# A change to a kernel

A Trainium2 kernel in raw Bass. Each change is traced through the code before it is run; then its result is given, and at the end why.

## The inputs

From the reference program:

~~~python
D_MODEL = 2048
BATCH = 1
SEQ = 256
DEPTH = 1
CHUNK = 64
N_META = 16
Q_BLOCK = 128
EPS = 1e-6
D_SSM = D_MODEL // 2
SSM_GROUP = 16
N_SSM_GROUPS = D_SSM // SSM_GROUP
SSM_STATE = 64
DT_MIN = 1e-3
DT_MAX = 1e-1
MLA_HEADS = 8
QK_NOPE = 128
QK_ROPE = 64
V_HEAD = 128
Q_LORA = 512
KV_LORA = 256
D_ATTN = MLA_HEADS * V_HEAD
ROPE_BASE = 10000.0
D_MIX = D_SSM + D_ATTN
D_IN = D_SSM + Q_LORA + KV_LORA + QK_ROPE
D_FF = 5504
CONV_W = 3
_first_inputs = first_inputs
_narrow_inputs = first_inputs
DEPTH_2 = 2
HEAD_DIM = 128
N_MIXERS = 4
HEADS_PER_MIXER = D_MODEL // HEAD_DIM // N_MIXERS
GROUP_WIDTH = HEADS_PER_MIXER * HEAD_DIM
MIX_WIDTH = N_MIXERS * GROUP_WIDTH
ROPE_THETA = 500000.0
ROPE_FRACTION = 4
NSA_KV_WIDTH = HEAD_DIM
NSA_CMP_BLOCK = 32
NSA_CMP_STRIDE = 16
NSA_CMP_HIDDEN = 256
NSA_SLC_BLOCK = 64
NSA_TOPK = 16
NSA_LOCAL_BLOCKS = 2
NSA_WINDOW = 512
DIFF_QK_DIM = HEAD_DIM // 2
D_FF_2 = 5632
CONV_WIDTH = 3
NEG_INF = -1e30
FORCE_SCORE = 1e9
def setup_inputs(seed=0):
    out = dict(first_inputs(seed))
    for name, value in second_inputs(seed + 1).items():
        if name != "x":
            out[name + "_2"] = value
    return out
def setup_inputs(seed=0):
    import zlib
    import numpy as np
    out = dict(_drawn_inputs(seed))
    spreads = {}
    factors = {'lam_re': 3.229,
     'norm_mix_pre_2': 8.0,
     'norm_mix_post_2': 8.0,
     'norm_mlp_pre_2': 8.0,
     'norm_mlp_post_2': 8.0,
     'nsa_pe_k_2': 8.0,
     'nsa_pe_v_2': 8.0,
     'nsa_cmp_k1_2': 8.0,
     'nsa_cmp_k2_2': 8.0,
     'nsa_cmp_v1_2': 8.0,
     'nsa_cmp_v2_2': 7.11,
     'fox_forget_bias_2': 8.0,
     'diff_lambda_2': 8.0,
     'diff_norm_2': 64.0,
     'mlp_conv_b_2': 28.234}
    for name, (base, spread) in spreads.items():
        noise = np.random.default_rng([zlib.crc32(name.encode()), seed]).standard_normal(out[name].shape)
        drawn = base * np.exp(spread * noise) if base else spread * noise
        out[name] = jnp.asarray(drawn.astype(out[name].dtype))
    for name, factor in factors.items():
        out[name] = (out[name] * factor).astype(out[name].dtype)
    return out
~~~

## The kernel

This version passes the check below. Parts that the changes do not touch are left out, as marked.

~~~python
import math
from contextlib import ExitStack
import concourse.bass as bass
import numpy as np
from concourse import mybir
F32 = mybir.dt.float32
F32R = mybir.dt.float32r
ALU = mybir.AluOpType
ACT = mybir.ActivationFunctionType
P = 128
D = 2048
DC = D // P
TILE = 2048
RAW = 4
EPS = 1e-6
NEG = -1e30
META, SEQ = 16, 256
T1 = META + SEQ
# ... lines 19 to 25 left out
J1 = T1 // 4
ANGLES = (1, 2, 3, 4, 8, 16, 32, 64, 128, 256)
SPANS = [(j, 2 ** j, 0, min(2 ** j, J1 - 2 ** j)) for j in range(7)]
LATE_SPANS = [*SPANS[:3], SPANS[6], *SPANS[3:5], (5, 32, 0, 16), (5, 48, 16, 16)]
# ... lines 30 to 35 stand in the diff
PASSES2 = (16, 14, 14)
LAYERS = 2
SCALE2 = 128 ** -0.5
SCALE_DIFF = 64 ** -0.5
NCMP = 15
CMPW = 16
TILES1 = dict(w_in=15, q_b=3, kv_b=2, glu=4, w_out=16)
N1 = sum(TILES1.values()) + 2 * sum(PASSES1) + DC * len(PASSES1)
# ... lines 44 to 47 left out
    def put(kind, k, halves, wide=TILE):
        nonlocal slots
        at = [slots + h for h in range(halves)]
# ... lines 51 to 63 left out
    for kind in "dcb":
# ... lines 65 to 86 left out
    at = 0
# ... lines 88 to 96 left out
def front_plan():
    uses, banks = {}, 0
    for name, count, each in (("in", 15, 1), ("sums", 1, 1), ("q_b", 1, 4), ("sums", 1, 1), ("q_b", 2, 4), ("k_b", 1, 8), ("rstd_t", 1, 1),
                              ("rope", 1, 5), ("v_b", 1, 6)):
        first = sum(1 for n, _ in uses if n == name)
        for k in range(first, first + count):
            uses[name, k] = banks
            banks += each
    return uses, banks
USE0, USES0 = front_plan()
# ... lines 107 to 113 stand in the diff
            banks += each
    at = 0
    for p, np_ in enumerate(PASSES1):
        for kind, ks, wide in (("up", range(2 * at, 2 * (at + np_)), TILE), ("dn", range(DC * p, DC * (p + 1)), np_ * P)):
# ... lines 118 to 123 left out
PLAN1, USE1, USES1 = back_plan()
# ... lines 125 to 132 left out
V1 = {}
# ... lines 134 to 136 left out
    V1[_name] = _at
    _at += _n
NV1 = _at
# ... lines 140 to 174 left out
        self.issued = 0
        self.serial = 0
        self.stopped = False
    def at(self, name, shape, offset, dtype=F32):
        self.serial += 1
        return self.nc.alloc_sbuf_tensor_at(f"{name}_{self.serial}", shape, dtype, offset=self.base + offset)
R_RAW = 0
R_WHI = R_RAW + RAW * TILE * 4
R_X = R_WHI + RAW * TILE * 4
CH = T1 * 4
R_XN = R_X + 16 * CH
R_F = R_XN + 32 * CH
R_Y = R_F + 32 * CH
R_C = R_Y + 16 * CH
R_C_SIZE = NC2 * 4 + 64
R_V = R_C + (R_C_SIZE + 31) // 32 * 32
R_S = R_V + (max(NV1, NV2) * 4 + 31) // 32 * 32
R_END = 212864
def build(nc, ins, outs, dbg=None, upto=None):
    ctx = ExitStack()
    with ctx:
        b = Builder(nc, ctx)
        assert R_S + 24000 < R_END, (R_S, R_END)
        sem = lambda n: ctx.enter_context(nc.semaphore(n))
        w_loaded = [sem(f"w_loaded{s}") for s in range(RAW)]
        w_hi = sem("w_hi")
        w_lo = sem("w_lo")
        w_used = sem("w_used")
        bank_free = sem("bank_free")
        stream_sems = [*w_loaded, w_hi, w_lo, w_used, bank_free]
        raw = b.at("raw", [P, RAW, TILE], R_RAW)
        whi = b.at("whi", [P, RAW, TILE], R_WHI, F32R)
        wlo = b.at("wlo", [P, RAW, TILE], R_RAW, F32R)
        eps = b.at("eps", [P, 1], R_END - 64)
        unused = b.at("unused", [P, 1], R_END - 32)
        G = [ctx.enter_context(nc.psum_tensor(f"gemm{s}", [P, 512], F32)) for s in range(RAW)]
        A = [ctx.enter_context(nc.psum_tensor(f"att{s}", [P, 512], F32)) for s in range(4)]
        stream = ins["stream"]
        class Phase:
# ... lines 214 to 220 left out
            def sem(self, name):
                s = nc.alloc_semaphore(f"{self.name}_{name}")
                self.sems.append(s)
                return s
# ... lines 225 to 240 left out
        v1 = b.at("vec1", [P, NV1], R_V)
        u1 = b.at("u", [P, 16, T1], R_Y)
        cur = {"c": c1, "map": C1}
        def cst(name, n):
            at = cur["map"][name]
            return c0[:, at:at + n] if at < HEAD else cur["c"][:, at - HEAD:at - HEAD + n]
        NB = TILES1["w_in"] + TILES1["q_b"] + TILES1["kv_b"]
        UB = USES0
# ... lines 249 to 261 left out
        PT = b.at("probs_t", [P, 2, 3 * 128], R_XN + 5 * CH)
        st = b.at("stats", [P, 4, 4], R_XN + 5 * CH + 4096)
        vv = b.at("values", [P, 3, 1024], R_S)
# ... lines 265 to 313 left out
        def rotations(eng, h, tmp, part, level, spans, first=0, last=len(SPANS)):
# ... lines 315 to 318 left out
            for i in range(first, last):
# ... lines 320 to 324 left out
                eng.tensor_tensor(tmp[:, 1, :, 0:w], sin[:, :, o:o + w], turn(0, j, h, w), ALU.mult).then_inc(part, 1)
                eng.wait_ge(part, i + 1)
                eng.tensor_tensor(cos[:, :, k:k + w], cos[:, :, k:k + w], tmp[:, 0, :, 0:w], ALU.subtract)
# ... lines 328 to 333 stand in the diff
                 "s5_in", "v_in", "c_in", "c_rest", "s5_rest", "eps_set", "dt_done", "decay", "mag_done", "angles_done", "sines",
                 "step", "powers", "early_to", "early_part", "zeroed", "late_to", "late_part", "d_in", "x_paired", "c_neg", "dec_done", "c_part", "c_done",
                 "bparted", "x_done"))
            (x_high, x_low, x_squared, x_summed, rooted, inverted, l_squared, l_added, l_summed, l_high, l_low, made, by_cos,
             swapped, by_sin) = (ph.sem(k) for k in (
                 "x_high", "x_low", "x_squared", "x_summed", "rooted", "inverted", "l_squared", "l_added", "l_summed", "l_high",
                 "l_low", "made", "by_cos", "swapped", "by_sin"))
            (b_part, b_done, e_made, e_kept, b_turned, b_kept, shifted, t_done, v_turned, v_kept, ub_turned, ub_kept, fed, parts,
             turned_, scan, read, vp_kept, y_turned, y_done, y_copied) = (ph.sem(k) for k in (
                 "b_part", "b_done", "e_made", "e_kept", "b_turned", "b_kept", "shifted", "t_done", "v_turned", "v_kept",
# ... lines 344 to 349 stand in the diff
            gain = lambda name, c: v1[:, V1[name] + c:V1[name] + c + 1]
            ident = lambda k: cst("ident", 128)[0:k, 0:k]
            pair = lambda c: slice(4 * c, 4 * c + 4)
            half = lambda g: slice(64 * g, 64 * g + 64)
            @ph.block.sync
            def _(sp):
                clear_old(sp)
                def load(n):
                    if n >= RAW:
                        sp.wait_ge(w_used, n - (RAW - 1))
                    wide = TILE if n < NB else PLAN1[n - NB][2]
                    sp.dma_start(raw[:, slot(n), 0:wide], ins["stream"][n][:, 0:wide]).then_inc(w_loaded[slot(n)], 16)
# ... lines 362 to 365 left out
                sp.dma_start(v1[:, :], ins["vec1"]).then_inc(v_in, 16)
# ... lines 367 to 371 left out
                load(1)
                load_x(2)
                load_x(3)
                load(2)
                sp.dma_start(braw[:, :, :, :], ins["s5"][:, 96:96 + 1024].rearrange("p (a q c) -> p a q c", a=2, c=16)).then_inc(s5_rest, 16)
                sp.dma_start(craw[:, :, :, :], ins["s5"][:, 1120:1120 + 1024].rearrange("p (a q c) -> p a q c", a=2, c=16)).then_inc(s5_rest, 16)
                load(3)
                sp.wait_ge(x_summed, 8)
                sp.dma_start(dm[:, :], ins["s5"][:, 2144:2144 + 512]).then_inc(d_in, 16)
# ... lines 381 to 390 stand in the diff
                pool.memset(xs[:, :, :, :, 0:1], 0.0).then_inc(zeroed, 1)
                pool.memset(dec[:, :, 0:1], 0.0).then_inc(zeroed, 1)
                pool.memset(tz[:, :, :, :], 0.0).then_inc(zeroed, 1)
# ... lines 394 to 407 left out
                def c_powers(c):
# ... lines 409 to 415 left out
                    if c >= 2:
                        pool.wait_ge(read, c - 1)
                    for part, (x, y, op) in enumerate(((pr, pi, ALU.add), (pi, pr, ALU.subtract))):
# ... lines 419 to 424 left out
                        pool.wait_ge(c_part, 2 * c + part + 1)
# ... lines 426 to 430 left out
                        pool.wait_ge(c_done, 2 * c + part + 1)
# ... lines 432 to 465 left out
            def _(pe):
                def step3(out, lh, ll, rh, rl, start, stop):
                    pe.matmul(out, lh, rh, start=start, stop=False)
                    pe.matmul(out, lh, rl, start=False, stop=False)
                    return pe.matmul(out, ll, rh, start=False, stop=stop)
# ... lines 471 to 641 left out
                for j in range(6):
# ... lines 643 to 651 left out
                    m.then_inc(made, 1)
                pe.wait_ge(made, 26)
                pe.sem_inc(w_used, 1)
# ... lines 655 to 666 left out
                def turn_p(u):
                    h, i = units[u]
                    nq = QT1[i][1]
                    if u == 0:
                        pe.wait_ge(vp_kept, 7)
# ... lines 672 to 675 left out
                    for j, (k0, n, _) in enumerate(key_tiles[i]):
                        m = pe.transpose(A[2 + u % 2][0:n, j * 128:j * 128 + nq], Pr[0:nq, u % 3, k0:k0 + n], ident(nq))
                    m.then_inc(p_turned, 1)
                def value(u):
                    h, i = units[u]
                    nq = QT1[i][1]
                    pe.wait_ge(copied, u + 1)
                    if u == 0:
                        pe.wait_ge(bank_free, UB)
# ... lines 685 to 693 stand in the diff
                        scores(s)
                    if 2 <= s < U + 2:
                        turn_p(s - 2)
                    if s >= 3:
# ... lines 698 to 703 stand in the diff
                    act.wait_ge(w_loaded[slot(n)], 16 * (n // RAW + 1))
                    if n >= RAW:
                        act.wait_ge(w_used, n - (RAW - 1))
                    wide = TILE if n < NB else PLAN1[n - NB][2]
                    act.copy(whi[:, slot(n), 0:wide], raw[:, slot(n), 0:wide]).then_inc(w_hi, 1)
                def root(std, bank_, dim):
                    act.activation(std, bank_[:, 0:T1], ACT.Sqrt, bias=eps[:, 0:1], scale=1.0 / dim).then_inc(rooted, 1)
                def keep_b(c):
                    for part in range(2):
                        act.wait_ge(b_turned, 2 * c + part + 1)
                        if c >= 1:
                            act.wait_ge(fed, c)
                        act.activation(wbt[:, part, :, :].rearrange("p q k -> p (q k)"), A[part][:, :], ACT.Copy).then_inc(b_kept, 1)
                def keep_t(c):
# ... lines 718 to 720 left out
                    if c >= 2:
                        act.wait_ge(read, c - 1)
# ... lines 723 to 726 left out
                def keep_v(c):
# ... lines 728 to 730 left out
                    act.activation(vt[0:J1, :, :, :], A[3][0:J1, :].rearrange("p (k g c) -> p g k c", k=4, g=8), ACT.Copy).then_inc(v_kept, 1)
                def keep_ub(c):
                    act.wait_ge(ub_turned, c + 1)
                    if c >= 2:
                        act.wait_ge(read, c - 1)
                    act.activation(ub[c % 2][:, :], A[3][:, 0:BLK], ACT.Copy).then_inc(ub_kept, 1)
                def keep_vp(c):
                    act.wait_ge(read, c + 1)
                    if c >= 1:
                        act.wait_ge(y_turned, c)
                    act.activation(vp[0:J1, :, :].rearrange("p s (g c) -> p s g c", g=8),
                                   (G if c == 7 else A)[2][0:J1, :].rearrange("p (g s c) -> p s g c", g=8, s=4), ACT.Copy).then_inc(vp_kept, 1)
                def finish(c):
                    act.wait_ge(y_turned, c + 1)
                    act.activation(u1[:, c, :].rearrange("p (j s) -> p s j", s=4), A[3][:, 0:BLK].rearrange("p (s j) -> p s j", s=4),
                                   ACT.Gelu_apprx_tanh).then_inc(y_done, 1)
# ... lines 747 to 760 left out
                def latent(c):
                    act.activation(qah[:, c, :] if c < 4 else kvh[:, c - 4, :], lat[:, 1 + c, :], ACT.Copy,
                                   scale=gain("q_a", c) if c < 4 else gain("kv_a", c - 4)).then_inc(l_high, 1)
# ... lines 764 to 785 left out
                for n in range(NB):
# ... lines 787 to 789 left out
                    if 1 <= i < 5:
# ... lines 791 to 793 left out
                        act.activation(sql[:, min(i, 2) - 1, :], lat[:, i, :], ACT.Square).then_inc(l_squared, 1)
                    if n == 14:
# ... lines 796 to 800 left out
                        for e in range(2):
                            act.activation(sql[:, e, :], lat[:, 5 + e, :], ACT.Square).then_inc(l_squared, 1)
# ... lines 803 to 809 left out
                def weigh(u):
                    h, i = units[u]
                    nq, nk = QT1[i][1], KEYS1[i]
# ... lines 813 to 815 left out
                    act.activation(Pr[0:nq, u % 3, 0:nk], Sm[0:nq, u % 2, 0:nk], ACT.Exp, bias=st[0:nq, 1, u % 4:u % 4 + 1],
                                   accum_out=st[0:nq, 2, u % 4:u % 4 + 1]).then_inc(expd, 1)
                def copy_turned(u):
                    h, i = units[u]
                    nq = QT1[i][1]
                    act.wait_ge(p_turned, u + 1)
                    if u >= 2:
                        act.wait_ge(valued, u - 1)
                    for n, at, w in ((80, 0, 80),) if i == 0 else ((128, 0, 128), (80, 128, 128)) if i == 1 else (
# ... lines 825 to 830 stand in the diff
                    if 2 <= s < U + 2:
# ... lines 832 to 837 stand in the diff
                def link(m):
                    count[0] += 1
                    m.then_inc(step, 1)
                    dve.wait_ge(step, count[0])
                def lo(n):
                    wide = TILE if n < NB else PLAN1[n - NB][2]
                    dve.wait_ge(w_hi, n + 1)
                    dve.tensor_tensor(wlo[:, slot(n), 0:wide], raw[:, slot(n), 0:wide], whi[:, slot(n), 0:wide].bitcast(F32),
                                      ALU.subtract).then_inc(w_lo, 1)
# ... lines 847 to 963 left out
                def low(dst, src, gain_, high):
                    return dve.scalar_tensor_tensor(out=dst, in0=src, scalar=gain_, in1=high.bitcast(F32), op0=ALU.mult, op1=ALU.subtract)
# ... lines 966 to 1036 left out
                for i in range(5):
# ... lines 1038 to 1046 left out
                    dve.sem_inc(bank_free, 1)
                for j in range(6):
                    dve.wait_ge(made, 21 + j)
# ... lines 1050 to 1054 left out
                def mask(u):
                    h, i = units[u]
                    nq, nk = QT1[i][1], KEYS1[i]
# ... lines 1058 to 1060 left out
                    dve.tensor_tensor_reduce(Sm[0:nq, u % 2, 0:nk], A[u % 2][0:nq, 0:nk], cst(("mask0", "mask1", "zero")[i], nk)[0:nq],
                                             1.0, -3e38, ALU.add, ALU.max, st[0:nq, 0, u % 4:u % 4 + 1]).then_inc(masked, 1)
                    dve.wait_ge(masked, u + 1)
                    dve.tensor_scalar(st[0:nq, 1, u % 4:u % 4 + 1], st[0:nq, 0, u % 4:u % 4 + 1], -1.0, None, ALU.mult).then_inc(maxed, 1)
                def weigh(u):
                    i = units[u][1]
                    nq, nk = QT1[i][1], KEYS1[i]
                    r = st[0:nq, 3, u % 4:u % 4 + 1]
                    dve.wait_ge(expd, u + 1)
                    dve.reciprocal(r, st[0:nq, 2, u % 4:u % 4 + 1]).then_inc(inv, 1)
                    dve.wait_ge(inv, u + 1)
                    dve.tensor_scalar(Pr[0:nq, u % 3, 0:nk], Pr[0:nq, u % 3, 0:nk], r, None, ALU.mult).then_inc(normed, 1)
                def out(u):
                    h, i = units[u]
                    q0, nq = QT1[i]
# ... lines 1076 to 1082 stand in the diff
                    if 1 <= s < U + 1:
# ... lines 1084 to 1103 stand in the diff
        rstd_a = b.at("rstd_attn", [P, TK], R_S + 13 * CH)
        rstd_f = b.at("rstd_ffn", [P, TK], R_S + 14 * CH)
        ug = b.at("u_gate", [P, 2, TK], R_S + 15 * CH)
        uv = b.at("u_value", [P, 2, T2], R_S + 17 * CH)
        cg1 = b.at("conv_gate1", [P, 2, T2], R_S + 19 * CH)
        ac1 = b.at("acted1", [P, 2, T2], R_S + 21 * CH)
        hid1 = b.at("hidden1", [P, 2, T2], R_S + 23 * CH)
        sq_sum1 = b.at("squares1", [P, T2], R_S + 25 * CH)
        y2 = b.at("y2", [P, DC, T2], R_Y)
        U1 = UB + USES1
# ... lines 1114 to 1127 stand in the diff
            slot = lambda n: n % RAW
            bank = lambda use: G[(UB + use) % 4]
            wide_of = lambda n: PLAN1[n - NB][2] if n < N1 else PLAN2[n - N1][2]
            gain = lambda name, c: v1[:, V1[name] + c:V1[name] + c + 1]
            @ph.block.sync
            def _(sp):
                clear_old(sp)
                for n in range(b.issued, N1 + RAW):
                    if n == NB + 24 + RAW:
# ... lines 1137 to 1141 left out
                    sp.wait_ge(w_used, n - (RAW - 1))
                    sp.dma_start(raw[:, slot(n), 0:wide_of(n)], stream[n][:, 0:wide_of(n)]).then_inc(w_loaded[slot(n)], 16)
# ... lines 1144 to 1147 left out
            def _(pool):
                for c in range(DC):
                    pool.wait_ge(bank_free, UB + USE1["dn", DC * last + c] + 1)
                    pool.memset(xT[:, c, tail], 0.0)
            @ph.block.tensor
            def _(pe):
                def split_step(out, n, at, left, hi_, lo_, start, stop):
                    pe.matmul(out, whi[:, slot(n), at:at + P], hi_, start=start, stop=False)
                    pe.matmul(out, whi[:, slot(n), at:at + P], lo_, start=False, stop=False)
                    return pe.matmul(out, wlo[:, slot(n), at:at + P], hi_, start=False, stop=stop)
                def pair_step(use, n, k, c, nk, pairs, cols):
                    both = bank(use)[:, :].rearrange("p (a t) -> p a t", a=2)
# ... lines 1160 to 1177 stand in the diff
                def sum_x(c):
# ... lines 1179 to 1216 stand in the diff
                    for k in (*range(8, 16), *range(8)):
                        m = out_step(t, k)
                    m.then_inc(w_used, 1)
                    sum_x(t - 2)
                for n in range(NB + 20, N1):
                    kind, k, wide = PLAN1[n - NB]
                    use = USE1[kind, k]
                    if kind == "up":
                        pe.wait_ge(w_lo, n + 1)
                        pe.wait_ge(bank_free, UB + use - 3)
# ... lines 1227 to 1241 left out
                    if c == 0:
                        for i in range(2):
                            pe.wait_ge(w_lo, n + i + 1)
                            pe.wait_ge(bank_free, UB + use + i - 3)
# ... lines 1246 to 1252 left out
                    elif c >= 2:
                        pe.wait_ge(w_lo, n + 1)
                        pe.wait_ge(bank_free, UB + use - 3)
# ... lines 1256 to 1258 left out
                    if p == last and c == DC - 1:
# ... lines 1260 to 1264 left out
                        for i in (DC - 2, DC - 1):
                            pe.wait_ge(y_squared, i + 1)
                            for h in range(2):
                                m = pe.matmul(A[0][:, h:h + 1], sq1[:, i % 4, h * P:h * P + P], cst("ones", 1), start=False,
                                              stop=(i == DC - 1), skip_group_check=True)
                            m.then_inc(y_summed, 1)
            @ph.block.scalar
            def _(act):
                def hi(n):
# ... lines 1274 to 1324 stand in the diff
                    act.wait_ge(x_done, c + 1)
                    act.activation(xp1[:, 0, c, :], xT[:, c, keep], ACT.Copy, scale=gain("ffn", c)).then_inc(x_high, 1)
                    if c >= 4:
                        act.wait_ge(x_summed, c - 3)
                    act.activation(sq1[:, c % 4, :], xT[:, c, keep], ACT.Square).then_inc(x_squared, 1)
                root(rstd_f[:, :], A[2], x_summed, DC, D)
                act.activation(unused[:, :], eps[:, :], ACT.Silu)
                for n in range(NB + 20, N1):
                    kind, k, wide = PLAN1[n - NB]
                    use = USE1[kind, k]
                    hi(n + 2)
                    if kind == "up":
                        j, odd = divmod(k, 2)
                        if odd:
# ... lines 1339 to 1343 left out
                            act.activation(uv[:, j % 2, :], bank(use)[:, T2:2 * T2], ACT.Copy).then_inc(u_copied, 1)
                            if j + 1 in (*up_at1, F1):
                                high_f(j)
                        else:
# ... lines 1348 to 1350 left out
                            act.activation(cg1[:, j % 2, :], ug[:, j % 2, TK - T2:TK], ACT.Identity, bias=gain("conv_b", j),
                                           scale=gain("conv2", j)).then_inc(ident, 1)
                    elif k // DC == last:
# ... lines 1354 to 1356 left out
                        act.wait_ge(bank_free, UB + use + 1)
                        if c >= 5:
                            act.wait_ge(gathered, c - 4)
                        act.activation(sq_sum1[:, :] if c == 0 else sq1[:, c % 4, 0:T2], y2[:, c, :], ACT.Square).then_inc(y_squared, 1)
            @ph.block.vector
            def _(dve):
                def lo(n):
                    dve.wait_ge(w_hi, n + 1)
                    dve.tensor_tensor(wlo[:, slot(n), 0:wide_of(n)], raw[:, slot(n), 0:wide_of(n)],
# ... lines 1366 to 1374 stand in the diff
                def invert(std, count):
                    dve.wait_ge(rooted, count)
                    dve.reciprocal(std, std).then_inc(inverted, 1)
                def low_f(j):
                    dve.wait_ge(f_high, j + 1)
                    at = j - up_at1[pass_of1(j)]
                    dve.tensor_tensor(fp1[:, 1, at, :], hid1[:, j % 2, :], fp1[:, 0, at, :].bitcast(F32), ALU.subtract).then_inc(f_low, 1)
                def out_evac(c):
                    use = USE1["w_out", c]
                    s, a = by_rms[:, 2 * (c % 2), :], by_rms[:, 2 * (c % 2) + 1, :]
                    dve.wait_ge(w_used, NB + 5 + c)
                    dve.tensor_tensor(a, bank(use)[:, 0:TK], rstd_a[:, :], ALU.mult).then_inc(bank_free, 1)
                    dve.tensor_tensor(s, bank(use + 1)[:, 0:TK], rstd_s[:, :], ALU.mult).then_inc(bank_free, 1)
                    dve.wait_ge(bank_free, UB + use + 2)
                    dve.tensor_tensor(s, s, a, ALU.add).then_inc(parted, 1)
                    dve.wait_ge(parted, c + 1)
                    dve.tensor_tensor(xT[:, c, keep], xT[:, c, keep], s, ALU.add).then_inc(x_done, 1)
# ... lines 1392 to 1417 stand in the diff
                for c in range(DC):
                    lo(NB + 6 + c)
                    out_evac(c)
# ... lines 1421 to 1423 left out
                for n in range(NB + 20, N1):
                    kind, k, wide = PLAN1[n - NB]
                    use = USE1[kind, k]
                    if kind == "up":
# ... lines 1428 to 1432 left out
                        if odd:
# ... lines 1434 to 1436 left out
                            dve.wait_ge(bank_free, UB + use + 1)
                            dve.tensor_tensor(u, u, rstd_f[:, TK - T2:TK], ALU.mult).then_inc(u_scaled, 1)
# ... lines 1439 to 1444 left out
                        else:
# ... lines 1446 to 1448 left out
                            dve.tensor_tensor(u, bank(use)[:, 0:TK], rstd_f[:, :], ALU.mult).then_inc(u_scaled, 1)
                            dve.wait_ge(u_scaled, k + 1)
                            dve.sem_inc(bank_free, 1)
# ... lines 1452 to 1484 left out
        cur.update(c=c2, map=C2)
# ... lines 1486 to 1498 left out
        PT = b.at("probs_t2", [P, 2, T2], R_Y + 14464)
# ... lines 1500 to 1526 left out
        gates = b.at("gates", [P, 2, 12], R_XT + 64)
# ... lines 1528 to 1585 left out
        def layer(l):
# ... lines 1587 to 1607 left out
            with Phase(f"layer{l}") as ph:
# ... lines 1609 to 1621 left out
                slot = lambda n: (n0 + n) % RAW
                bank = lambda use: G[(u0 + use) % 4]
                wide_of = lambda n: PLAN2[n % N2][2]
                gain = lambda name, c: v2[:, V2[name] + c:V2[name] + c + 1]
# ... lines 1626 to 1659 left out
                def _(pe):
# ... lines 1661 to 1809 left out
                    for n, (kind, k, wide, mid, end) in enumerate(PLAN2):
# ... lines 1811 to 1881 left out
                        elif kind == "w2":
                            if k == 0:
                                pe.wait_ge(z_low, 4)
                            for e in range(4):
                                pe.wait_ge(bank_free, u0 + use + e - 3)
                                for j in range(4):
                                    lo = (4 * e + j) * P
# ... lines 1889 to 1939 left out
                def _(act):
                    def hi(n):
                        if n0 + n >= n_all:
                            return
                        wide = wide_of(n)
                        act.wait_ge(w_loaded[slot(n)], 16 * ((n0 + n) // RAW + 1))
                        act.wait_ge(w_used, n0 + n - (RAW - 1))
                        act.copy(whi[:, slot(n), 0:wide], raw[:, slot(n), 0:wide]).then_inc(w_hi, 1)
# ... lines 1948 to 1992 left out
                    def side(z):
# ... lines 1994 to 2020 left out
                        if 2 <= n < 6:
                            act.wait_ge(rms_sum, n - 1)
                            act.activation(sqd[:, n - 2, :], A[(n - 1) % 2][:, 0:T2], ACT.Sqrt, bias=eps[:, 0:1],
                                           scale=1.0 / 128).then_inc(d_rooted, 1)
# ... lines 2025 to 2030 left out
                    def root(std, sums, after, count):
                        act.wait_ge(after, count)
                        act.activation(std, sums, ACT.Sqrt, bias=eps[:, 0:1], scale=1.0 / D).then_inc(rooted, 1)
# ... lines 2034 to 2108 left out
                def _(dve):
                    def lo(n):
                        if n0 + n >= n_all:
                            return
                        wide = wide_of(n)
                        dve.wait_ge(w_hi, n0 + n + 1)
                        dve.tensor_tensor(wlo[:, slot(n), 0:wide], raw[:, slot(n), 0:wide],
                                          whi[:, slot(n), 0:wide].bitcast(F32), ALU.subtract).then_inc(w_lo, 1)
# ... lines 2117 to 2168 left out
                    def weigh(u):
# ... lines 2170 to 2181 left out
                        keep = x.get("valid")
# ... lines 2183 to 2185 left out
                    count = 0
# ... lines 2187 to 2341 left out
                    def evac(n, kind, k):
# ... lines 2343 to 2355 left out
                        elif kind in ("b", "c", "d"):
                            if kind == "b" and k == 0:
                                dve.wait_ge(scored, first_of[0])
                            q4, k4, scale = dict(b=(q4b, k4b, SCALE2), c=(q4c, k4c, SCALE2), d=(q4d, k4d, SCALE_DIFF))[kind]
# ... lines 2360 to 2428 left out
        with Phase("store") as ph:
            rooted, inverted, spread, scaled, joined, own_scaled, own_joined, stored = (ph.sem(k) for k in (
# ... lines 2431 to 2478 left out
def _cols(w, first, count, width=P, nk=DC):
# ... lines 2480 to 2587 left out
def constants():
    f = np.float32
    eye, ones = np.eye(P, dtype=f), np.ones((P, P), f)
# ... lines 2591 to 2595 left out
    for (q0, nq), nk in list(zip(QT1, KEYS1))[:2]:
# ... lines 2597 to 2638 left out
~~~

## The check

Each version is built for the chip and then run in the instruction-level simulator with its race detector on. The run must end, and the outputs must be finite and agree with the reference within bounds. A version can fail by a data race, a semaphore race, a deadlock, NaN or inf, wrong values, a read of memory that it has not written, or a refusal by the build. The simulator fills memory that was never written with NaN and refuses most reads of bytes that still belong to an earlier tile.

## Change 1, to the kernel above

~~~diff
--- before.py
+++ after.py
@@ -30,6 +30,8 @@
 LATE_AT = {1: (0, 3), 2: (3, 4), 3: (4, 6), 5: (6, 7), 7: (7, 8)}
 S0 = 4
 LATE = (2, 6, 10)
+GLU_AT = 12
+ATTN_AT = (12, 13, 14, 16, 19, 22, 25)
 KEYS1 = (80, 208, 272)
 T2 = SEQ
 FF2 = 5632
@@ -107,7 +109,7 @@
 TK = T1 - META + 2
 def back_plan():
     plan, uses, banks = [], {}, 0
-    for kind, count, each in (("glu", TILES1["glu"], 2), ("w_out", TILES1["w_out"], 2)):
+    for kind, count, each in (("glu", TILES1["glu"], 0), ("w_out", TILES1["w_out"], 2)):
         for k in range(count):
             plan.append((kind, k, TILE))
             uses[kind, k] = banks
@@ -328,6 +330,13 @@
                 eng.tensor_tensor(sin[:, :, k:k + w], sin[:, :, k:k + w], tmp[:, 1, :, 0:w], ALU.add).then_inc(level, 1)
         units = [(h, i) for h in range(HEADS1) for i in range(3)]
         U = len(units)
+        keep = slice(T1 - TK, T1)
+        tail = slice(META, T1)
+        op1 = b.at("out_pair1", [P, 2, DC, TK], R_F, F32R)
+        gate = b.at("gate", [P, 4, TK], R_S + 16 * CH)
+        sqa = b.at("sq_attn", [P, 3, TK], R_S + 20 * CH)
+        half_bias = b.at("half_bias", [P, 8], R_V + NV1 * 4 + 568)
+        eps4 = b.at("eps4", [P, 1], R_V + NV1 * 4 + 600)
         with Phase("front") as ph:
             (s5_in, v_in, c_in, c_rest, s5_rest, eps_set, dt_done, decay, mag_done, angles_done, sines, step, powers, early_to,
              early_part, zeroed, late_to, late_part, d_in, x_paired, c_neg, dec_done, c_part, c_done, bparted, x_done) = (ph.sem(k) for k in (
@@ -344,6 +353,8 @@
                  "ub_turned", "ub_kept", "fed", "parts", "turned", "scan", "read", "vp_kept", "y_turned", "y_done", "y_copied"))
             (scored, masked, maxed, expd, inv, normed, p_turned, copied, valued, taken, reloaded) = (ph.sem(k) for k in (
                 "scored", "masked", "maxed", "expd", "inv", "normed", "p_turned", "copied", "valued", "taken", "reloaded"))
+            g_made, g_high, g_low, halved, gated, z_done, a_high, a_low, a_squared, a_added = (ph.sem(k) for k in (
+                "g_made", "g_high", "g_low", "halved", "gated", "z_done", "a_high", "a_low", "a_squared", "a_added"))
             x_in = [ph.sem(f"x_in{k}") for k in range(4)]
             slot = lambda n: n % RAW
             bank = lambda use: G[use % 4]
@@ -381,10 +392,12 @@
                 sp.dma_start(c1[:, C1["rot"] - HEAD:NC1 - HEAD], ins["const1"][:, C1["rot"]:NC1]).then_inc(c_rest, 16)
                 for n in range(RAW, NB + RAW):
                     load(n)
-                b.issued = NB + RAW
                 sp.wait_ge(bparted, 8)
                 sp.wait_ge(parts, 8)
                 sp.dma_start(xT[:, :, :], ins["hT"].rearrange("p (c t) -> p c t", c=DC)).then_inc(reloaded, 16)
+                for n in range(NB + RAW, NB + 4 + RAW):
+                    load(n)
+                b.issued = NB + 4 + RAW
                 sp.wait_ge(reloaded, 16)
             @ph.block.gpsimd
             def _(pool):
@@ -685,9 +698,26 @@
                     if u >= 2:
                         pe.wait_ge(taken, u - 1)
                     for j, (k0, n, w) in enumerate(key_tiles[i]):
-                        m = pe.matmul(G[u % 2][:, 0:nq], vv[0:n, w, h * 128:(h + 1) * 128], PT[0:n, u % 2, j * 128:j * 128 + nq],
+                        m = pe.matmul(G[0][:, u % 2 * P:u % 2 * P + nq], vv[0:n, w, h * 128:(h + 1) * 128], PT[0:n, u % 2, j * 128:j * 128 + nq],
                                       start=(j == 0), stop=(j == len(key_tiles[i]) - 1))
                     m.then_inc(valued, 1)
+                def glu(t, part):
+                    n = NB + t
+                    if part == 0:
+                        pe.wait_ge(w_lo, n + 1)
+                        if t == 0:
+                            pe.wait_ge(vp_kept, 8)
+                            pe.wait_ge(y_copied, 2)
+                        else:
+                            pe.wait_ge(gated, 2 * t)
+                    for k in (range(0, 3), range(3, 6), range(6, 8))[part]:
+                        if t == 0:
+                            pe.wait_ge(g_low, k + 1)
+                        for e in range(2):
+                            at = slice(k * 256 + e * P, k * 256 + e * P + P)
+                            m = step3(G[2 + e][:, 0:TK], whi[:, slot(n), at], wlo[:, slot(n), at], op1[:, 0, k, :], op1[:, 1, k, :], k == 0, k == 7)
+                    if part == 2:
+                        m.then_inc(w_used, 1)
                 pe.wait_ge(by_sin, 10)
                 for s in range(U + 3):
                     if s < U:
@@ -698,6 +728,8 @@
                         value(s - 3)
                     if s in LATE:
                         side(20 + LATE.index(s))
+                    if 0 <= s - GLU_AT < 12:
+                        glu(*divmod(s - GLU_AT, 3))
             @ph.block.scalar
             def _(act):
                 def hi(n):
@@ -825,6 +857,22 @@
                             (128, 0, 64), (16, 128, 64), (128, 256, 64)):
                         m = act.activation(PT[0:n, u % 2, at:at + w], A[2 + u % 2][0:n, at:at + w], ACT.Copy)
                     m.then_inc(copied, 1)
+                def g_split(c):
+                    act.activation(op1[:, 0, c, :], u1[:, c, keep], ACT.Copy).then_inc(g_high, 1)
+                def gates(t):
+                    act.wait_ge(w_used, NB + t + 1)
+                    act.wait_ge(halved, 1)
+                    for e in range(2):
+                        c = 2 * t + e
+                        if c >= 4:
+                            act.wait_ge(z_done, c - 3)
+                        act.activation(gate[:, c % 4, :], G[2 + e][:, 0:TK], ACT.Tanh, bias=half_bias[:, c:c + 1], scale=0.5).then_inc(gated, 1)
+                def attn_high(h):
+                    act.wait_ge(taken, 3 * h + 3)
+                    act.activation(op1[:, 0, 8 + h, :], u1[:, 8 + h, keep], ACT.Copy, scale=gain("attn", h)).then_inc(a_high, 1)
+                    if h >= 3:
+                        act.wait_ge(a_added, h - 2)
+                    act.activation(sqa[:, 0 if h == 0 else 1 + h % 2, :], u1[:, 8 + h, keep], ACT.Square).then_inc(a_squared, 1)
                 for s in range(U + 3):
                     if s < U:
                         weigh(s)
@@ -832,6 +880,23 @@
                         copy_turned(s - 2)
                     if s in LATE:
                         side(20 + LATE.index(s))
+                    if s == 3:
+                        act.wait_ge(fed, 8)
+                    if 3 <= s < 9:
+                        g_split(s - 3)
+                    if s == GLU_AT:
+                        act.wait_ge(y_copied, 2)
+                        for c in (6, 7):
+                            act.activation(u1[:, c, keep], u1[:, c, keep], ACT.Gelu_apprx_tanh).then_inc(g_made, 1)
+                        act.wait_ge(g_made, 2)
+                        for c in (6, 7):
+                            g_split(c)
+                    if s in (5, 9, 18, 21):
+                        hi(22 + (5, 9, 18, 21).index(s))
+                    if s >= GLU_AT + 3 and (s - GLU_AT) % 3 == 0 and s <= GLU_AT + 12:
+                        gates((s - GLU_AT) // 3 - 1)
+                    if s in ATTN_AT:
+                        attn_high(ATTN_AT.index(s))
             @ph.block.vector
             def _(dve):
                 count = [0]
@@ -1076,7 +1141,24 @@
                     dve.wait_ge(valued, u + 1)
                     if u == 0:
                         dve.wait_ge(x_done, 8)
-                    dve.tensor_copy(u1[:, 8 + h, q0:q0 + nq], G[u % 2][:, 0:nq]).then_inc(taken, 1)
+                    dve.tensor_copy(u1[:, 8 + h, q0:q0 + nq], G[0][:, u % 2 * P:u % 2 * P + nq]).then_inc(taken, 1)
+                def g_rest(c):
+                    dve.wait_ge(g_high, c + 1)
+                    dve.tensor_tensor(op1[:, 1, c, :], u1[:, c, keep], op1[:, 0, c, :].bitcast(F32), ALU.subtract).then_inc(g_low, 1)
+                def z_twice(c):
+                    dve.wait_ge(gated, c + 1)
+                    dve.scalar_tensor_tensor(out=u1[:, c, keep], in0=gate[:, c % 4, :], scalar=1.0, in1=u1[:, c, keep],
+                                             op0=ALU.add, op1=ALU.mult).then_inc(z_done, 1)
+                def attn_low(h):
+                    dve.wait_ge(a_high, h + 1)
+                    low(op1[:, 1, 8 + h, :], u1[:, 8 + h, keep], gain("attn", h), op1[:, 0, 8 + h, :]).then_inc(a_low, 1)
+                    if h >= 1:
+                        dve.wait_ge(a_squared, h + 1)
+                        if h >= 2:
+                            dve.wait_ge(a_added, h - 1)
+                        dve.tensor_tensor(sqa[:, 0, :], sqa[:, 0, :], sqa[:, 1 + h % 2, :], ALU.add).then_inc(a_added, 1)
+                dve.memset(eps4[:, :], 4 * EPS)
+                dve.tensor_scalar(half_bias[:, :], v1[:, V1["b_glu"]:V1["b_glu"] + 8], 0.5, None, ALU.mult).then_inc(halved, 1)
                 for s in range(U + 4):
                     if s < U:
                         mask(s)
@@ -1084,20 +1166,30 @@
                         weigh(s - 1)
                     if s >= 4:
                         out(s - 4)
-                    if s in (12, 18):
-                        lo(20 + s // 18)
+                    if s in (9, 13, 16, 19, 22, 25):
+                        lo(20 + (9, 13, 16, 19, 22, 25).index(s))
                     if s in LATE:
                         side(20 + LATE.index(s))
+                    if s == 7:
+                        dve.wait_ge(read, 8)
+                    if 7 <= s < 13:
+                        g_rest(s - 7)
+                    if s == GLU_AT + 1:
+                        g_rest(6)
+                        g_rest(7)
+                    if s >= GLU_AT + 4 and (s - GLU_AT - 1) % 3 == 0 and s <= GLU_AT + 13:
+                        t = (s - GLU_AT - 1) // 3 - 1
+                        z_twice(2 * t)
+                        z_twice(2 * t + 1)
+                    if s in ATTN_AT:
+                        attn_low(ATTN_AT.index(s))
         v2 = b.at("vec2", [P, NV2], R_V)
         R_XT, R_FT = R_XN + 2 * DC * T2 * 4, R_F + 2 * DC * T2 * 4
         by_token = b.at("by_token", [P, 4], R_XT + 992)
         root_t, nought = by_token[:, 0:2], by_token[:, 2:4]
         c2 = b.at("const2", [P, NC2 - HEAD], R_C + 4 * HEAD)
-        gp = b.at("g_pair", [P, 2, 8, TK], R_XN, F32R)
         xp1 = b.at("x_pair1", [P, 2, DC, TK], R_XN, F32R)
-        op1 = b.at("out_pair1", [P, 2, DC, TK], R_F, F32R)
         fp1 = b.at("f_pair1", [P, 2, DC, T2], R_F, F32R)
-        gate = b.at("gate", [P, 4, TK], R_S)
         sq1 = b.at("sq1", [P, 4, TK], R_S + 4 * CH)
         by_rms = b.at("by_rms", [P, 4, TK], R_S + 8 * CH)
         rstd_s = b.at("rstd_ssm", [P, TK], R_S + 12 * CH)
@@ -1114,14 +1206,12 @@
         F1 = sum(PASSES1)
         up_at1 = [sum(PASSES1[:p]) for p in range(len(PASSES1))]
         pass_of1 = lambda j: max(p for p in range(len(PASSES1)) if up_at1[p] <= j)
-        keep = slice(T1 - TK, T1)
-        tail = slice(META, T1)
         last = len(PASSES1) - 1
         with Phase("back") as ph:
-            (made, g_high, g_low, a_high, a_low, gated, z_done, s_high, s_low, a_squared, a_summed, squared, summed, x_done,
+            (a_high, a_low, s_high, s_low, a_squared, a_added, a_summed, squared, summed, x_done,
              x_high, x_low, x_squared, x_summed, rooted, inverted, parted, u_copied, u_added, u_scaled, ident, conv, acted,
              hid_done, f_high, f_low, halved, y_squared, gathered, y_summed, v_loaded, c_loaded) = (ph.sem(k) for k in (
-                 "made", "g_high", "g_low", "a_high", "a_low", "gated", "z_done", "s_high", "s_low", "a_squared", "a_summed",
+                 "a_high", "a_low", "s_high", "s_low", "a_squared", "a_added", "a_summed",
                  "squared", "summed", "x_done", "x_high", "x_low", "x_squared", "x_summed", "rooted", "inverted", "parted",
                  "u_copied", "u_added", "u_scaled", "ident", "conv", "acted", "hid_done", "f_high", "f_low", "halved",
                  "y_squared", "gathered", "y_summed", "v_loaded", "c_loaded"))
@@ -1160,18 +1250,10 @@
                     pe.matmul(both, whi[:, slot(n), k * P:k * P + P], pairs[:, :, c, cols], start=(k == 0), stop=False, skip_group_check=True)
                     return pe.matmul(bank(use)[:, 0:T2], wlo[:, slot(n), k * P:k * P + P], pairs[:, 0, c, cols], start=False,
                                      stop=(k == nk - 1), skip_group_check=True)
-                def glu_step(t, k):
-                    for e in range(2):
-                        m = split_step(bank(USE1["glu", t] + e)[:, 0:TK], NB + t, k * 256 + e * P, None, gp[:, 0, k, :], gp[:, 1, k, :],
-                                       k == 0, k == 7)
-                    return m
                 def out_step(t, k):
                     half = 1 if k < 8 else 0
                     out = bank(USE1["w_out", t] + half)[:, 0:TK]
                     return split_step(out, NB + 4 + t, k * P, None, op1[:, 0, k, :], op1[:, 1, k, :], k % 8 == 0, k % 8 == 7)
-                def sum_a(c):
-                    pe.wait_ge(a_squared, c + 1)
-                    pe.matmul(A[1][:, 0:TK], cst("ones", 128), sq1[:, c % 4, :], start=(c == 0), stop=(c == 7)).then_inc(a_summed, 1)
                 def sum_s(c):
                     pe.wait_ge(squared, c + 1)
                     pe.matmul(A[0][:, 0:TK], cst("ones", 128), sq1[:, c % 4, :], start=(c == 0), stop=(c == 7)).then_inc(summed, 1)
@@ -1179,38 +1261,22 @@
                     pe.wait_ge(x_squared, c + 1)
                     pe.matmul(A[2][:, 0:TK], cst("ones", 128), sq1[:, c % 4, :], start=(c == 0), stop=(c == DC - 1)).then_inc(x_summed, 1)
                 for t in range(2):
-                    pe.wait_ge(w_lo, NB + t + 1)
-                for k in range(8):
-                    pe.wait_ge(g_low, k + 1)
-                    for t in range(2):
-                        m = glu_step(t, k)
-                        if k == 7:
-                            m.then_inc(w_used, 1)
-                for c in range(8):
-                    sum_a(c)
-                for t in range(2, 4):
-                    pe.wait_ge(w_lo, NB + t + 1)
-                    pe.wait_ge(bank_free, UB + USE1["glu", t] - 2)
-                    for k in range(8):
-                        m = glu_step(t, k)
-                    m.then_inc(w_used, 1)
-                    for c in range(4 * t - 8, 4 * t - 4) if t == 2 else (4, 5):
-                        sum_s(c)
-                for t in range(2):
                     pe.wait_ge(w_lo, NB + 5 + t)
                     pe.wait_ge(bank_free, UB + USE1["w_out", t] - 2)
-                    if t == 0:
-                        pe.wait_ge(a_low, 8)
-                    for k in range(8, 16):
+                    for k in range(8, 15):
                         out_step(t, k)
-                sum_s(6)
-                sum_s(7)
+                pe.wait_ge(a_low, 1)
+                for t in range(2):
+                    out_step(t, 15)
+                pe.wait_ge(a_added, 1)
+                pe.matmul(A[1][:, 0:TK], cst("ones", 128), sqa[:, 0, :], start=True, stop=True).then_inc(a_summed, 1)
                 for k in range(8):
                     pe.wait_ge(s_low, k + 1)
                     for t in range(2):
                         m = out_step(t, k)
                         if k == 7:
                             m.then_inc(w_used, 1)
+                    sum_s(k)
                 for t in range(2, DC):
                     pe.wait_ge(w_lo, NB + 5 + t)
                     pe.wait_ge(bank_free, UB + USE1["w_out", t] - 2)
@@ -1274,51 +1340,23 @@
                     act.wait_ge(w_loaded[slot(n)], 16 * (n // RAW + 1))
                     act.wait_ge(w_used, n - (RAW - 1))
                     act.copy(whi[:, slot(n), 0:wide_of(n)], raw[:, slot(n), 0:wide_of(n)]).then_inc(w_hi, 1)
-                def root(std, bank_, after, count, dim):
+                def root(std, bank_, after, count, dim, little=eps):
                     act.wait_ge(after, count)
-                    act.activation(std, bank_[:, 0:TK], ACT.Sqrt, bias=eps[:, 0:1], scale=1.0 / dim).then_inc(rooted, 1)
-                def sig(c):
-                    if c >= 4:
-                        act.wait_ge(z_done, c - 3)
-                    act.activation(gate[:, c % 4, :], bank(USE1["glu", c // 2] + c % 2)[:, 0:TK], ACT.Sigmoid,
-                                   bias=gain("b_glu", c)).then_inc(gated, 1)
+                    act.activation(std, bank_[:, 0:TK], ACT.Sqrt, bias=little[:, 0:1], scale=1.0 / dim).then_inc(rooted, 1)
                 def ssm_out(c):
-                    act.wait_ge(z_done, c + 1)
                     act.activation(op1[:, 0, c, :], u1[:, c, keep], ACT.Copy, scale=gain("ssm", c)).then_inc(s_high, 1)
                     if c >= 4:
                         act.wait_ge(summed, c - 3)
-                    else:
-                        act.wait_ge(a_summed, c + 5)
                     act.activation(sq1[:, c % 4, :], u1[:, c, keep], ACT.Square).then_inc(squared, 1)
                 def high_f(j):
                     act.wait_ge(hid_done, j + 1)
                     act.activation(fp1[:, 0, j - up_at1[pass_of1(j)], :], hid1[:, j % 2, :], ACT.Copy).then_inc(f_high, 1)
+                act.activation(op1[:, 0, 15, :], u1[:, 15, keep], ACT.Copy, scale=gain("attn", 7)).then_inc(a_high, 1)
+                act.activation(sqa[:, 2, :], u1[:, 15, keep], ACT.Square).then_inc(a_squared, 1)
                 for c in range(8):
-                    if c >= 6:
-                        act.activation(u1[:, c, keep], u1[:, c, keep], ACT.Gelu_apprx_tanh).then_inc(made, 1)
-                        act.wait_ge(made, c - 5)
-                    act.activation(gp[:, 0, c, :], u1[:, c, keep], ACT.Copy).then_inc(g_high, 1)
-                hi(NB + 2)
-                for c in range(8):
-                    act.activation(op1[:, 0, 8 + c, :], u1[:, 8 + c, keep], ACT.Copy, scale=gain("attn", c)).then_inc(a_high, 1)
-                    if c >= 4:
-                        act.wait_ge(a_summed, c - 3)
-                    act.activation(sq1[:, c % 4, :], u1[:, 8 + c, keep], ACT.Square).then_inc(a_squared, 1)
-                    if c == 4:
-                        hi(NB + 3)
-                for t in range(4):
-                    act.wait_ge(w_used, NB + t + 1)
-                    sig(2 * t)
-                    sig(2 * t + 1)
-                    if t >= 2:
-                        hi(NB + t + 2)
-                    if t >= 1:
-                        ssm_out(2 * t - 2)
-                        ssm_out(2 * t - 1)
-                ssm_out(6)
-                ssm_out(7)
-                root(rstd_a[:, :], A[1], a_summed, 8, 1024)
-                root(rstd_s[:, :], A[0], summed, 8, 1024)
+                    ssm_out(c)
+                root(rstd_a[:, :], A[1], a_summed, 1, 1024)
+                root(rstd_s[:, :], A[0], summed, 8, 1024, eps4)
                 for c in range(DC):
                     if c < 15 or True:
                         hi(NB + 6 + c)
@@ -1366,9 +1404,6 @@
                                       whi[:, slot(n), 0:wide_of(n)].bitcast(F32), ALU.subtract).then_inc(w_lo, 1)
                 def low(dst, src, gain_, high):
                     return dve.scalar_tensor_tensor(out=dst, in0=src, scalar=gain_, in1=high.bitcast(F32), op0=ALU.mult, op1=ALU.subtract)
-                def z(c):
-                    dve.wait_ge(gated, c + 1)
-                    dve.tensor_tensor(u1[:, c, keep], u1[:, c, keep], gate[:, c % 4, :], ALU.mult).then_inc(z_done, 1)
                 def ssm_low(c):
                     dve.wait_ge(s_high, c + 1)
                     low(op1[:, 1, c, :], u1[:, c, keep], gain("ssm", c), op1[:, 0, c, :]).then_inc(s_low, 1)
@@ -1392,26 +1427,12 @@
                 def x_lower(c):
                     dve.wait_ge(x_high, c + 1)
                     low(xp1[:, 1, c, :], xT[:, c, keep], gain("ffn", c), xp1[:, 0, c, :]).then_inc(x_low, 1)
+                dve.wait_ge(a_high, 1)
+                low(op1[:, 1, 15, :], u1[:, 15, keep], gain("attn", 7), op1[:, 0, 15, :]).then_inc(a_low, 1)
+                dve.wait_ge(a_squared, 1)
+                dve.tensor_tensor(sqa[:, 0, :], sqa[:, 0, :], sqa[:, 2, :], ALU.add).then_inc(a_added, 1)
                 for c in range(8):
-                    dve.wait_ge(g_high, c + 1)
-                    dve.tensor_tensor(gp[:, 1, c, :], u1[:, c, keep], gp[:, 0, c, :].bitcast(F32), ALU.subtract).then_inc(g_low, 1)
-                lo(NB + 2)
-                for c in range(8):
-                    dve.wait_ge(a_high, c + 1)
-                    low(op1[:, 1, 8 + c, :], u1[:, 8 + c, keep], gain("attn", c), op1[:, 0, 8 + c, :]).then_inc(a_low, 1)
-                lo(NB + 3)
-                for t in range(4):
-                    for c in (2 * t, 2 * t + 1):
-                        z(c)
-                        dve.wait_ge(gated, c + 1)
-                        dve.sem_inc(bank_free, 1)
-                    if t >= 2:
-                        lo(NB + t + 2)
-                    if t >= 1:
-                        ssm_low(2 * t - 2)
-                        ssm_low(2 * t - 1)
-                ssm_low(6)
-                ssm_low(7)
+                    ssm_low(c)
                 invert(rstd_a[:, :], 1)
                 invert(rstd_s[:, :], 2)
                 dve.wait_ge(inverted, 2)
~~~

### Trace

1. Hunks in order.
   - Constants `GLU_AT` and `ATTN_AT` are added.
   - `back_plan` gives glu 0 banks, so `w_out` starts at use 0.
   - `keep`, `tail` and `op1` (R_F) move up. `gate` (R_S+16CH), `sqa` (R_S+20CH), `half_bias` and `eps4` (after vec1) are new.
   - Ten front semaphores are added.
   - SP issues loads 24..27 in front.
   - PE: `value` writes two column halves of `G[0]` instead of `G[0]`/`G[1]`. New `glu` writes `G[2]`, `G[3]`.
   - ACT: `g_split`, `gates`, `attn_high`, and hi(22..25).
   - DVE: `out` reads the halves of `G[0]`. `g_rest`, `z_twice`, `attn_low` and lo(20..25) are added.
   - Back: the glu blocks go, head 7 remains, and `root` takes `eps4`.

2. Do the formulas survive? The gate is now `ACT.Tanh` with scale 0.5 and bias 0.5·b, then `(gate + 1) * u1`, which is 2·z·sigmoid. The mean square is then 4 times larger, and `root(rstd_s..., eps4)` uses 4·EPS. The factor 2 cancels in the normed value, because `ssm_out` and `ssm_low` read the same doubled `u1`. Closed.

3. Weight stream. NB = 15+3+2 = 20, and glu tiles are 20..23.
   - `load(24)` waits w_used 21, which is tile 20 released by `glu(0, 2)`. `load(27)` waits 24, from `glu(3, 2)` at s=23.
   - hi(22), hi(23), hi(24), hi(25) fall at s=5, 9, 18, 21 and wait w_used 19, 20, 21, 22. Count 21 comes at PE s=14 and 22 at s=17.
   - lo(20..25) fall at s=9, 13, 16, 19, 22, 25. lo(24) at s=22 follows hi(24) at s=18, and lo(25) at s=25 follows hi(25) at s=21.
   - glu(1) at s=15 needs w_lo 22, given at DVE s=13. glu(3) at s=21 needs 24, given at s=19.
   - Back resumes at `hi(NB + 6 + c)` = 26, and `out_evac(0)` waits w_used 25, raised by w_out 0 and 1.
   
   The counts meet.

4. Bank count. UB = 15+1+4+1+8+8+1+5+6 = 49. Previously glu added eight `bank_free` increments in back. The removed `dve.sem_inc(bank_free, 1)` loop goes together with the `0` in `back_plan`. `w_out` 0 now uses G[1], G[2], and `w_out` 1 uses G[3], G[0]. The waits are 47 and 49, and t=2 waits 51. Consistent.

5. Can the new waits form a cycle?
   - PE s=12 `glu(0,0)` needs g_low 3. DVE gives it at s=9 (`g_rest(0..5)` at s=7..12).
   - PE s=13 needs g_low 6, from DVE s=12. PE s=14 needs 8, from DVE s=13 after ACT s=12 `g_split(6)` and `g_split(7)`.
   - ACT s=15 `gates(0)` needs w_used 21, from PE s=14.
   - PE s=15 `glu(1,0)` needs gated 2, from ACT s=15. ACT's earlier needs at s=15 (scores 15, turn 13) are issued before glu on PE.
   - `z_twice` runs at DVE s=16, 19, 22, 25. `gates(2)` at s=21 reuses gate slot 0 after z_done 1, given at s=16.
   
   No cycle appears here. `dve.wait_ge(read, 8)` at s=7 and `act.wait_ge(fed, 8)` at s=3 depend on `side`, whose lines are left out; no finding rests on them.

6. Attention output. `attn_high(0..6)` waits taken 3, 6, ..., 21. For h=6 that is `out(20)` at DVE s=24, before s=25. `attn_high(3)` rewrites sqa slot 2 after a_added 1, which `attn_low(1)` raised. `attn_low(h)` for h>=2 waits a_added h-1 before adding again into slot 0. Head 7 is handled in back: slot 2, then `a_added` 1, then one matmul. That gives eight squares. Closed.

7. Sizes. `op1` takes 2·16·258·4 = 33024 bytes of R_F's 32·1088 = 34816. `gate` takes 4128 of 4352. `sqa` ends before R_S+23CH. Most of what else front keeps in R_F and R_S is left out. `half_bias` and `eps4` lie past vec1 at +568 and +600, beside unprinted buffers. Nothing printed shows an overlap with another buffer of front.

8. GLU banks. `glu` fills `G[2]` and `G[3]` over three steps. ACT reads them only after w_used, attached to the last matmul (e=1, k=7). The next tile's `pe.wait_ge(gated, 2 * t)` orders the rewrite. The Trainium skill's PSUM page says a start matmul clears bits over its own bank only, so starts in `G[0]` between parts do not disturb these sums. For t=0, vp of chunk 7 sits in `G[2]`, covered by `vp_kept` 8. Closed.

9. Now the value bank. `m = pe.matmul(G[0][:, u % 2 * P:...]` for unit u waits `taken` u-1, so outs 0..u-2 are complete. DVE reads `G[0][:, u % 2 * P:...]` in `out(u)` after `valued` u+1.
   - Take u=10 on PE, s=13: it writes columns 0..nq and waits taken 9, so `out(8)` is done.
   - `out(9)` reads columns 128.. of the same bank at DVE s=13 and needs only valued 10, which `value(9)` raised at PE s=12.
   - Does another wait order `out(9)` before `value(10)`? `copied` 11 comes from ACT `copy_turned(10)` at s=12, which needs p_turned 11. That transpose needs the probabilities of unit 10, which DVE `weigh(10)` normalises at s=11, before `out(7)`. `glu` stands after `value` in the PE step. None of these implies `out(9)`.
   - In the other direction, `out(9)` waits valued 10, not 11.
   
   So nothing printed orders the two. Columns are disjoint, so no byte is shared. Both touch one 2 KiB bank, and partitions 0..127 on both sides cover every quadrant.

10. Was this so before? Units u and u-1 had `G[0]` and `G[1]`, so `taken >= u-1` was the exact wait for reuse of a bank. With one bank it is a wait for reuse of a half. The PSUM page states that any two engines on one bank × quadrant at once collide, disjoint columns included, and that guarding must be by bank. Does the start matmul also hurt the waiting half? It clears written-bits of the whole bank, not data, and unit u-1's group is complete, so values would survive apart from the collision.

11. Back. `out_step(t, 8..14)` reads `op1` rows written in front with no wait, and relies on the phase boundary, whose code is left out. `out_step(t, 15)` waits `a_low` 1. `sum_s(k)` after `s_low` k+1 lets `ssm_out(4)` see `summed` 1. No cycle there.

12. Weighing. Streams, counts, arithmetic and the new GLU banks close. One place stays open on the printed lines: PE `value(u)` and DVE `out(u-1)` in the same bank `G[0]` with no order between them, from u=1 on. It recurs for every unit and sits in steps where both engines are active. The forecast is a PSUM bank conflict. The remaining doubt is whether disjoint columns of one bank are reported, and the unseen tenants of R_F.

Verdict before the run: it fails with a data race (chance of passing: 36 in 100).

### Result

The version failed with a data race.

~~~text
PsumBankConflict: PSUM bank conflict (core 0): DVE READ(gemm0) and the earlier PE WRITE(gemm0) both use PSUM bank 0, partitions 0-31, and nothing orders them: the earlier instruction is PE instruction #1385 and engine DVE is only synchronized with PE instructions through #1380.
Prior Instruction I-2120 :  PE Matmult out=[dt.float32@gemm0_set+128:[[512, 128], [1, 128]]] in=[dt.float32@probs_t_26_74_set+512:[[768, 80], [1, 128]], dt.float32@values_28_76_set+1024:[[3072, 80], [1, 128]]] start_tensor_calc=False stop_tensor_calc=True tile_size=(128, 128) tile_position=(0, 0)  update:S[front_valued]++1
Current Instruction I-3756 : DVE TensorCopy wait:S[front_x_done]>=8 out=[dt.float32@u_12_60_set+2176:[[4352, 128], [1, 80]]] in=[dt.float32@gemm0_set:[[512, 128], [1, 80]]]  update:S[front_taken]++1
~~~

## Trying a fix

Step 9 found it: PE #1385 is `value(1)`, writing from column 128 of `gemm0`; the TensorCopy is `out(0)`, synchronized only through #1380. To keep the one-bank layout, the repair can order `out(u - 1)` before `value(u)`; waiting for `taken` u does so and leaves `G[1]` free.

~~~diff
--- before.py
+++ after.py
@@ -696,6 +696,6 @@
                     if u == 0:
                         pe.wait_ge(bank_free, UB)
-                    if u >= 2:
-                        pe.wait_ge(taken, u - 1)
+                    if u >= 1:
+                        pe.wait_ge(taken, u)
                     for j, (k0, n, w) in enumerate(key_tiles[i]):
                         m = pe.matmul(G[0][:, u % 2 * P:u % 2 * P + nq], vv[0:n, w, h * 128:(h + 1) * 128], PT[0:n, u % 2, j * 128:j * 128 + nq],
~~~

Each `value(u)` now follows `out(u - 1)`, and `out(u)` already waits `valued` u+1, so PE and DVE alternate in `G[0]`. The new risk is a cycle: PE step s now needs DVE's `out(s - 4)` of the same step. That needs `value(s - 4)` and the scores of step s, both issued earlier on PE. The printed tails of step s-1 also close; the unprinted `side` lines and tenants of R_F and R_S leave doubt. Chance of passing: 77 in 100.

The patched version passed the check.

The run confirms the order for this check; the patched version was not run on a chip. It cures the fault: `value(u)` now waits for `out(u - 1)`, the wait that one shared bank needs. It gives up the overlap of a unit's product with the previous unit's copy, and no more of the change. The feared cycle did not appear. At s=4 the new wait also needs `x_done` 8 through `out(0)`, and the lines that raise it are left out; the pass closes that for this check only. On the printed lines, giving the units `G[0]` and `G[1]` again is another place to mend.

## Why change 1 failed

The deciding rule, in the message and in the Trainium skill's PSUM page, is exclusion per bank and 32-partition quadrant; disjoint columns do not help. Before the change, alternate units had their own banks, and `taken >= u - 1` was exactly the wait for reuse two units later. On a chip (not run) an overlap would raise `PSUM_COLLISION`, and the page measured wrong data for colliding readers.

The trace in hindsight. The forecast was right, by the real cause. Step 9 decided it, step 12 put the start at u=1, and step 10 gave the correct per-bank rule.

Step 3 has one slip: "waits w_used 25, raised by w_out 0 and 1". The glu tiles bring the count to 24, so w_out 0 alone brings 25; w_out 1 brings 26. Step 1 also lists lo(20..25) as added, but lo(20) and lo(21) already stood at s=12 and 18 and only moved; lo(22..25) are new there. It calls `gate` new as well, but the back phase already had it at `R_S`, and it only moved. The verdict is unaffected.

The first result settles that disjoint columns are reported. The patched version's pass settles, for this check only, the left-out `side` waits (step 5), the tenants of R_F and R_S (step 7) and the phase boundary (step 11).

To carry over. When a change packs two alternating PSUM results into disjoint columns of one bank, check whether the writer's wait still covers another engine's read of the previous unit: a wait that freed a bank two units back now frees only those columns, while exclusion is per bank and quadrant.
